# A change to a kernel

A Trainium2 kernel in raw Bass. Each change is traced through the code before it is run; then its result is given, and at the end why.

## The inputs

From the reference program:

~~~python
D_MODEL = 1024
BATCH = 1
SEQ = 512
DEPTH = 2
N_EVEN = (DEPTH + 1) // 2
N_ODD = DEPTH // 2
ALPHA = (2 * DEPTH) ** 0.25
BETA = (8 * DEPTH) ** -0.25
LN_EPS = 1e-5
SC_WIDTH = D_MODEL
SC_KERNEL = 3
SSM_INNER = D_MODEL
SSM_HEADDIM = 64
SSM_HEADS = SSM_INNER // SSM_HEADDIM
SSM_GROUPS = 2
SSM_STATE = 128
SSM_CONV = 4
SSM_CHUNK = 128
SSM_XBC = SSM_INNER + 2 * SSM_GROUPS * SSM_STATE
MIX0_IN = 3 * SC_WIDTH + SSM_INNER + SSM_XBC + SSM_HEADS
MIX0_OUT = SC_WIDTH + SSM_INNER
FOX_HEADS = 16
FOX_HEADDIM = D_MODEL // FOX_HEADS
FOX_WIDTH = FOX_HEADS * FOX_HEADDIM
FOX_IN = 3 * FOX_WIDTH + FOX_HEADS
FOX_BLOCK = 128
D_FF = 2816
FFN_KERNEL = 3
N_MIXERS = 2
N_ATTN_LAYERS = (DEPTH + N_MIXERS - 1) // N_MIXERS
N_GMLP_LAYERS = DEPTH // N_MIXERS
HEAD_DIM = 64
N_HEADS = D_MODEL // HEAD_DIM
N_KV_HEADS = N_HEADS // 4
KV_GROUP = N_HEADS // N_KV_HEADS
Q_WIDTH = N_HEADS * HEAD_DIM
KV_WIDTH = N_KV_HEADS * HEAD_DIM
QKV_WIDTH = Q_WIDTH + 2 * KV_WIDTH
GRID_W = 64
def setup_inputs(seed=0):
    out = dict(first_inputs(seed))
    for name, value in second_inputs(seed + 1).items():
        if name != "x":
            out[name + "_2"] = value
    return out
def setup_inputs(seed=0):
    import zlib
    import numpy as np
    out = dict(_drawn_inputs(seed))
    spreads = {}
    factors = {'ssm_conv_b': 8.0,
     'ssm_d': 3.624,
     'ssm_norm_g': 8.0,
     'ffn_conv_b': 8.0,
     'norm1_g_2': 3.237,
     'attn_q_norm_g_2': 8.0,
     'attn_k_norm_g_2': 8.0,
     'gmlp_b_in_2': 8.0,
     'gmlp_ln_g_2': 5.559,
     'gmlp_ln_b_2': 44.852,
     'gmlp_b_s_2': 5.918}
    for name, (base, spread) in spreads.items():
        noise = np.random.default_rng([zlib.crc32(name.encode()), seed]).standard_normal(out[name].shape)
        drawn = base * np.exp(spread * noise) if base else spread * noise
        out[name] = __import__('jax').numpy.asarray(drawn.astype(out[name].dtype))
    for name, factor in factors.items():
        out[name] = (out[name] * factor).astype(out[name].dtype)
    return out
~~~

## The kernel

This version passes the check below. Parts that the changes do not touch are left out, as marked.

~~~python
from contextlib import ExitStack
import numpy as np
import concourse.bass as bass
from concourse import mybir
F32 = mybir.dt.float32
F32R = mybir.dt.float32r
ALU = mybir.AluOpType
ACT = mybir.ActivationFunctionType
AX = mybir.AxisListType
P = 128
T = 512
NT = T // P
D = 1024
KD = D // P
HALF = 512
UNIT = 1024
RING = 4
# ... lines 18 to 20 left out
HD = 64
# ... lines 22 to 35 left out
TSLOTS = 8
QT = (0, 2, 3, 1)
# ... lines 38 to 41 left out
UNITS = [("xbc", 12), ("z", 8), ("scp", 16), ("scb", 8), ("out0", 16), ("up0", 44), ("dn0", 22),
         ("fqk", 16), ("fv", 8), ("fo", 8), ("up1", 44), ("dn1", 22), ("qkv", 12), ("o", 8),
         ("mu0", 32), ("md0", 32), ("gv", 24), ("gu", 24), ("go", 24), ("mu1", 32), ("md1", 32)]
U0 = {}
_n = 0
for _name, _k in UNITS:
    U0[_name] = _n
    _n += _k
TOTAL_UNITS = _n
NUNITS = dict(UNITS)
END = {k: U0[k] + NUNITS[k] for k in U0}
JIT = [("out0", 8), ("dn0", 11), ("fo", 4), ("dn1", 11), ("o", 4), ("md0", 16), ("go", 12), ("md1", 16)]
PAIRS = dict(JIT)
A0 = {}
_n = 0
for _name, _k in JIT:
# ... lines 58 to 63 stand in the diff
KEEP_START = (14, 24)
NRM_COUNT = {t: NRM_ORDER.index((t, 0)) + 1 for t in range(4)}
SMALL_AFTER, FORGET_AFTER, CUM_AFTER = 3, 8, 11
MIX = 24
TOK_AT, CUMS_AT = (0, 1, 2), 3
R_AT = (4, 9, 14, 19)
# ... lines 70 to 75 stand in the diff
    if e < 8:
        return [0] if e == 3 else [2 * e - 7, 2 * e - 6]
    return [e + 1] if e + 1 < NGM else []
def host_constants():
# ... lines 80 to 86 left out
    row = (t // 64 - (T // 64) // 2).astype(np.float32)
# ... lines 88 to 94 left out
    onehot = np.zeros((P, 16), np.float32)
# ... lines 96 to 98 left out
def build(nc, a, out):
    with ExitStack() as ctx:
        build_in(ctx, nc, a, out)
def build_in(ctx, nc, a, out):
# ... lines 103 to 108 left out
    def at(name, shape, offset, dt=F32):
        return nc.alloc_sbuf_tensor_at(name, shape, dt, offset=offset)
    def take(name, shape, dt=F32):
        words = int(np.prod(shape[1:]))
        t = at(name, shape, cursor[0], dt)
        cursor[0] += (4 * words + 31) // 32 * 32
        assert cursor[0] <= base + 4 * slab_words, (name, cursor[0] - base - 4 * slab_words)
        return t
# ... lines 117 to 120 left out
    xhi = take("xhi", [P, KD, T], F32R)
    xlo = take("xlo", [P, KD, T], F32R)
# ... lines 123 to 126 left out
    arena_at = cursor[0]
    ARENA = 86 * KB
    take("arena", [P, ARENA])
    def arena(name, shape, kb):
        assert kb * KB + int(np.prod(shape[1:])) <= ARENA, name
        return at(name, shape, arena_at + 1024 * kb)
    def scratch(name, shape, kb, dt=F32):
        assert kb * KB + int(np.prod(shape[1:])) <= 32 * KB, name
        return at(name, shape, xt_at + 1024 * kb, dt)
    def actmem(name, shape, kb):
        assert kb * KB + int(np.prod(shape[1:])) <= 16 * KB, name
        return at(name, shape, act_at + 1024 * kb)
    consts = take("consts", [P, 4, P])
    ident, tri, ones, cmask = (consts[:, i] for i in range(4))
    NTAB = 6
    tab = take("tab", [P, NTAB * P])
# ... lines 143 to 148 stand in the diff
    nscale = take("nscale", [P, 4, KD])
    stats = take("stats", [P, NT, 6, 6])
    mv = take("mv", [P, NT, 2])
    sumsq = take("sumsq", [P, NT, 2])
    std = take("std", [P, NT])
    rstd = take("rstd", [P, NT])
    std2 = take("std2", [P, NT])
# ... lines 156 to 159 left out
    ps = ctx.enter_context(nc.psum_tensor("ps", [P, 8, 512], F32))
    tabraw = arena("tabraw", [P, NTAB, P], 60)
    wf_raw = arena("wf_raw", [P, KD, 16], 84)
    ya_yb = arena("ya_yb", [P, 16, T], 0)
# ... lines 164 to 171 left out
    sm = actmem("sm", [P, 16, NT, 16], 12)
# ... lines 173 to 183 left out
    junk = scratch("junk", [P, D], 4)
# ... lines 185 to 188 left out
    gs = arena("gs", [P, 2, T], 52)
    acc = arena("acc", [P, 48, P], 56)
# ... lines 191 to 207 stand in the diff
    qr = arena("qr", [P, NT, 16, HD], 40)
    kr = arena("kr", [P, NT, 4, 2, HD], 56)
    q1raw = arena("q1raw", [P, NT, T], 64)
    v2 = arena("v2", [P, NT, 256], 72)
    cs = arena("cs", [P, NT, 2, HD], 76)
    qkg = arena("qkg", [P, 2, HD], 78)
    gcs = arena("gcs", [P, 2, NT, 2, HD], 80)
# ... lines 215 to 233 left out
    def sem(name):
        return ctx.enter_context(nc.semaphore(name))
    raw_in = [sem(f"raw_in{i}") for i in range(RING)]
    w_hi, w_lo = sem("w_hi"), sem("w_lo")
    unit_done = sem("unit_done")
    tile_done = sem("tile_done")
    a_hi, a_lo = sem("a_hi"), sem("a_lo")
    consts_in, small_in = sem("consts_in"), sem("small_in")
    ident_in, xa_in, xb_in = sem("ident_in"), sem("xa_in"), sem("xb_in")
    tab_zero, tab_in, tab_tp, tab_ready = sem("tab_zero"), sem("tab_in"), sem("tab_tp"), sem("tab_ready")
    prep = sem("prep")
    wf_hi, wf_lo, f_mm = sem("wf_hi"), sem("wf_lo"), sem("f_mm")
    narrow_mm, narrow_ev = sem("narrow_mm"), sem("narrow_ev")
    res_add, gated = sem("res_add"), sem("gated")
    stat_done, aggr_done, sq_done, std_done, rstd_done = (
        sem("stat_done"), sem("aggr_done"), sem("sq_done"), sem("std_done"), sem("rstd_done"))
    nrm_done, xt_tp, xt_ev, xt_hi, xt_lo = (
        sem("nrm_done"), sem("xt_tp"), sem("xt_ev"), sem("xt_hi"), sem("xt_lo"))
    gb_in, res_mul, res_done = sem("gb_in"), sem("res_mul"), sem("res_done")
    half_sq, rms_std, rms_rstd = sem("half_sq"), sem("rms_std"), sem("rms_rstd")
    xbc_aff, xbc_conv, xbc_silu = sem("xbc_aff"), sem("xbc_conv"), sem("xbc_silu")
    sc_h, sc_step, scb_done, z_done = sem("sc_h"), sem("sc_step"), sem("scb_done"), sem("z_done")
    dts, dta = sem("dt_dve"), sem("dt_act")
    tok_tp, tok_ev_a, tok_ev_d = sem("tok_tp"), sem("tok_ev_act"), sem("tok_ev_dve")
    cums_mm, ssd_cb, ssd_off, ssd_r, ssd_d, ssd_e, ssd_cbm, ssd_m, ssd_x, ssd_mm, ssd_y, ssd_prev = (
        sem(n) for n in ("cums_mm", "ssd_cb", "ssd_off", "ssd_r", "ssd_d", "ssd_e", "ssd_cbm", "ssd_m", "ssd_x", "ssd_mm",
                         "ssd_y", "ssd_prev"))
    gt_u, gt_sq, gt_std, gt_r, gt_n, gt_tp, gt_ev = (
        sem(n) for n in ("gate_u", "gate_sq", "gate_std", "gate_r", "gate_n", "gate_tp", "gate_ev"))
    ff_act, ff_dve = sem("ff_act"), sem("ff_dve")
# ... lines 264 to 270 stand in the diff
    at_rc, at_rv = sem("at_recip_copied"), sem("at_recip_value")
    q_sq, q_sum, q_std, q_step, v_ev, q1_copied, q1_sq, q1_step, bd_tp, bd_ev_a, bd_ev_d, qkg_in, q_tab = (
        sem(n) for n in ("q_sq", "q_sum", "q_std", "q_step", "v_ev", "q1_copied", "q1_sq", "q1_step", "build_tp",
                         "build_ev_act", "build_ev_dve", "qkg_in", "q_tab"))
    gate_out, gate_in = sem("gate_out"), sem("gate_in")
    relu_done, mlp_done = sem("relu_done"), sem("mlp_done")
    gu_ev, bb_in0, bb_in1, gv_add, gv_gelu, gv_stat, gv_aggr, gv_std, gv_rstd, gv_nrm = (
        sem(n) for n in ("gu_ev", "bb_in0", "bb_in1", "gv_add", "gv_gelu", "gv_stat", "gv_aggr", "gv_std",
                         "gv_rstd", "gv_nrm"))
    bb_in = [bb_in0, bb_in1]
    ws_in, bs_in, ws_tp, ws_ev, rs_mm, rs_ev, gm_mm, gm_k, gm_z, gm_uv = (
        sem(n) for n in ("ws_in", "bs_in", "ws_tp", "ws_ev", "rs_mm", "rs_ev", "gm_mm", "gm_k", "gm_z", "gm_uv"))
    out_in = sem("out_in")
# ... lines 284 to 327 left out
    def run(eng, n, body):
        q, r = divmod(n, RING)
        if q > 1:
            with eng.Fori(0, q) as i:
                for j in range(RING):
                    body(i * RING + j, j)
        else:
            for j in range(q * RING):
                body(j, j)
        for j in range(r):
            body(q * RING + j, j)
# ... lines 339 to 412 left out
    def _(sp):
# ... lines 414 to 450 left out
    def _(pool):
# ... lines 452 to 456 left out
            def step(ins):
                nonlocal n
                ins.then_inc(q1_step, 1)
                n += 1
# ... lines 461 to 494 left out
    def act_whi(act, start, e, j):
        u, s = start + e, (start + j) % RING
        if isinstance(u, int) and u >= LAST:
            return
        wait_raw(act, start, e, j)
        if not isinstance(u, int):
            act.wait_ge(unit_done, e + (start - RING + 1))
        elif u >= RING:
            act.wait_ge(unit_done, u - RING + 1)
        act.activation(whi[:, s], raw[:, s], ACT.Copy).then_inc(w_hi, 1)
    AHEAD = 3
    def bank_f(j):
        return 4 + j % 4
# ... lines 508 to 527 left out
    def act_xbc(act):
        S = U0["xbc"]
        def tap(e, j):
            if not isinstance(e, int) or e:
                act_whi(act, S + AHEAD, e, j)
            act.wait_ge(unit_done, e + (S + 1))
# ... lines 534 to 537 left out
        def silu(e, j):
            act.wait_ge(xbc_conv, e * 3 + 3)
            dst = xbcT[:, e:e + 1] if isinstance(e, int) else xbcT[:, bass.ds(e, 1)]
            act.activation(dst, cv0[:, j % 2:j % 2 + 1], ACT.Silu).then_inc(xbc_silu, 1)
# ... lines 542 to 550 left out
    def act_narrow(act, q):
        act.wait_ge(narrow_mm, q + 1)
        act.activation(narrow[0:16], ps[0:16, 1], ACT.Copy).then_inc(narrow_ev, 1)
    def act_soft_exp(act, s_dve, s_act):
        act.wait_ge(s_dve, 3)
        act.activation(sm[:, 3], sm[:, 2], ACT.Exp, scale=-1.0).then_inc(s_act, 1)
# ... lines 557 to 565 stand in the diff
            act.wait_ge(unit_done, S + 4 * h + 4)
            for t in range(NT):
                act.activation(zs[:, t, h * HALF:(h + 1) * HALF], ps[:, 4 * (1 - h) + t], ACT.Silu).then_inc(z_done, 1)
        for e in range(8):
            act_whi(act, S + AHEAD, e, e % 4)
# ... lines 571 to 574 left out
            if e == 3:
                act_soft_log(act, dts, dta)
                act.wait_ge(small_in, 16 * 5)
                act.activation(sm[:, 8, 0], small[:, 1], ACT.Exp).then_inc(dta, 1)
# ... lines 579 to 581 left out
    def act_mix(act):
        S = U0["scp"]
        for v in range(MIX):
            act_whi(act, S + AHEAD, v, v % 4)
            if v < 16 and v % 2:
                i, b = v // 4, v % 4 // 2
                act.wait_ge(unit_done, S + v + 1)
                if i:
# ... lines 590 to 595 stand in the diff
                t, r = divmod(g, 3)
                act.wait_ge(tok_tp, g + 1)
                if r < 2:
                    act.activation(xs_tok[:, t, r * HALF:(r + 1) * HALF], ps[:, g % 4], ACT.Copy).then_inc(tok_ev_a, 1)
                else:
                    act.activation(b_tok[:, t], ps[:, g % 4, 0:256], ACT.Copy).then_inc(tok_ev_a, 1)
        if v == CUMS_AT:
            act.wait_ge(dts, 15)
            act.activation(sm[:, 12], sm[:, 15], ACT.Exp).then_inc(dta, 1)
            act.activation(sm[:, 13], sm[:, 11], ACT.Exp).then_inc(dta, 1)
            act.activation(sm[:, 14], ps[:, 0, 64:128].rearrange("p (c h) -> p c h", c=NT), ACT.Exp).then_inc(dta, 1)
        if v in R_AT:
# ... lines 608 to 611 left out
            for h in range(HEADS):
                if h % 8 == 0:
                    act.wait_ge(ssd_r, 2 * c + h // 8 + 1)
                act.activation(mbuf[:, h], ps[:, h // 4, (h % 4) * P:(h % 4 + 1) * P], ACT.Relu, scale=-1.0,
                               bias=sm[:, 11, c, h:h + 1]).then_inc(ssd_d, 1)
            for g in range(2):
                m = mbuf[:, 8 * g:8 * g + 8]
                act.wait_ge(ssd_d, 16 * c + 8 * g + 8)
                act.activation(m, m, ACT.Exp, scale=-1.0).then_inc(ssd_e, 1)
        if v in Y_AT:
            c = Y_AT.index(v)
            act.wait_ge(gt_u, c + 1)
            for g in range(2):
                act.activation(ssd_sq[:, g], xs_tok[:, c, g * HALF:(g + 1) * HALF], ACT.Square,
# ... lines 626 to 633 stand in the diff
        step(3, 3, 0, 0)
        for k in range(KD):
            act.wait_ge(gt_tp, k + 1)
            act.activation(ya_yb[:, 8 + k], ps[:, 4 + k % 4], ACT.Copy, scale=col("normg", k)).then_inc(gt_ev, 1)
        act.wait_ge(gt_ev, 8)
    def act_first_splits(act, src):
        for m in range(2):
            act.activation(ahi[:, m], src[:, 2 * m:2 * m + 2], ACT.Copy).then_inc(a_hi, 1)
    def act_jit(act, name, src, after_h0=None, last=False, head=None):
        H, S, A = PAIRS[name], U0[name], A0[name]
        def split(m0, e, j, k0):
            k = k0 + e
            x = src[:, 2 * k:2 * k + 2] if isinstance(k, int) else src[:, bass.ds(e * 2 + 2 * k0, 2)]
            act.activation(ahi[:, (m0 + j) % 2], x, ACT.Copy).then_inc(a_hi, 1)
        def step(m0, k0, e, j, whi_too=True):
            if whi_too:
                act_whi(act, S + m0 + 1, e, j)
            act.wait_ge(unit_done, e + (S + m0 - 1))
            split(m0, e, j, k0)
        first = 2
        if head:
            head(act, split, step)
            first = 4
        else:
            split(0, 0, 0, 0)
            split(1, 0, 0, 1)
        run(act, H - first, lambda e, j: step(first, first, e, j))
        for e in range(3):
            step(H + e, e, 0, 0)
        if after_h0:
            after_h0()
        n = H - 3 - (1 if last else 0)
        if n:
            run(act, n, lambda e, j: step(H + 3, 3, e, j))
        if last:
            step(2 * H - 1, H - 1, 0, 0, whi_too=False)
# ... lines 670 to 687 left out
    def act_ffn(act, L):
        S, FA, FD = U0[f"up{L}"], 66 * L, 110 * L
        for lo, hi, ada in FFN_PARTS:
            if lo == 10:
                act_first_splits(act, hid_ff)
            with act.Fori(lo, hi) as i:
                for b in range(2):
                    pr = i * 2 + b
                    act_whi(act, S + AHEAD, i * RING + 2 * b, 2 * b)
                    act.wait_ge(unit_done, i * RING + (S + 2 * b + 1))
                    act.activation(gt[:, b], ps[:, bank_f(2 * b)], ACT.Identity, scale=col(f"cw{L}_2g", pr),
                                   bias=col(f"cb{L}g", pr)).then_inc(ff_act, 1)
# ... lines 700 to 707 left out
                    act.wait_ge(unit_done, i * RING + (S + 2 * b + 2))
                    if lo:
                        act.wait_ge(ff_dve, i * 10 + (FD + 5 * b - 5))
                    act.activation(ut[:, b], ps[:, bank_f(2 * b + 1)], ACT.Identity, scale=col(f"cw{L}_2u", pr),
                                   bias=col(f"cb{L}u", pr)).then_inc(ff_act, 1)
                    act.wait_ge(ff_dve, i * 10 + (FD + 5 * b + 2))
                    act.activation(gs[:, b], gt[:, b], ACT.Silu).then_inc(ff_act, 1)
# ... lines 715 to 726 stand in the diff
                act_soft_exp(act, fl_dve, fl_act)
            if e == FORGET_AFTER + 1:
                act_soft_log(act, fl_dve, fl_act)
    def act_attn(act, A, ptb, causal, hook=None, build=None):
        B, G = 64 * A, 32 * A
        def p_out(w):
            if w < 0:
                return
            N = (QT[w % 4] + 1) * P if causal else T
            act.wait_ge(at_tp, B + 2 * w + 1)
            if w >= 4:
                act.wait_ge(at_pv, G + w - 3)
            z = 2 * w % TSLOTS
            act.activation(ptb[:, z, 0:N], ps[:, TBANK, 0:N], ACT.Copy).then_inc(at_pt_a, 1)
        for g in range(32 + LAG):
            if hook:
                hook(g)
            p_out(g - LAG)
            if g < 32:
                N = (QT[g % 4] + 1) * P if causal else T
                act.wait_ge(at_max, G + g + 1)
                for n in (2 * g, 2 * g + 1):
                    if n >= PSLOTS:
                        act.wait_ge(at_tp, B + n - PSLOTS + 1)
                    act.activation(pbuf[:, n % PSLOTS, 0:N], ps[:, n % 4, 0:N], ACT.Exp, bias=rowst[:, 0, n:n + 1],
                                   accum_out=rowst[:, 1, n:n + 1]).then_inc(at_exp, 1)
            if build:
                build(g)
# ... lines 755 to 803 left out
    def act_qkv(act):
        S = U0["qkv"]
# ... lines 806 to 808 left out
        for e in range(13):
            if e < 12:
                act_whi(act, S + AHEAD, e, e % 4)
            if e in (4, 8):
# ... lines 813 to 823 left out
                act.activation(hsum[:, 1, :, 0:nh], hsum[:, 0, :, 0:nh], ACT.Sqrt, scale=1.0 / HD,
                               bias=eps_ln[:, 1:2]).then_inc(q_std, 1)
# ... lines 826 to 842 left out
    def act_mlp(act, L):
        S = U0[f"mu{L}"]
# ... lines 845 to 859 left out
    def act_gv(act):
        S = U0["gv"]
# ... lines 862 to 892 left out
    def act_gu(act):
        S = U0["gu"]
# ... lines 895 to 903 left out
    def ffn_head(L):
        def head(act, split, step):
# ... lines 906 to 911 left out
    def gate_head(s):
        def head(act, split, step):
# ... lines 914 to 918 left out
            if s == 0:
                act.wait_ge(at_o, 16)
# ... lines 921 to 923 left out
            act.wait_ge(unit_done, U0[("o", "md0", "go", "md1")[s]])
# ... lines 925 to 927 left out
    def _(act):
# ... lines 929 to 937 left out
        act_ln_tail(act, 0, "out0", a["ln_mix_g"][0:1], a["ln_mix_b"][0:1])
        act_xt(act, 1, lambda k: col("lnm0g", k), lambda k: col("lnm0b", k))
        act_ffn(act, 0)
        act_jit(act, "dn0", hid_ff, head=ffn_head(0))
        act_ln_tail(act, 1, "dn0", a["ln_ffn_g"][0:1], a["ln_ffn_b"][0:1])
        act.dma_start(wf_raw[:], w_fox[:, :, 3 * D:3 * D + 16]).then_inc(small_in, 16)
        act_xt(act, 2, lambda k: col("lnf0g", k), lambda k: col("lnf0b", k))
# ... lines 945 to 957 stand in the diff
        act_jit(act, "dn1", hid_ff, head=ffn_head(1))
        act_double_tail(act, 3, "dn1")
# ... lines 960 to 964 left out
        def beside(g):
            if g == 4:
                act_q1_std(act)
            if g == 28:
                act.wait_ge(at_o, 12)
                act_first_splits(act, oT2)
        act_attn(act, 1, ptb2, False, hook=beside, build=lambda g: act_build_at(act, g))
        for s, (name, src) in enumerate((("o", oT2), ("md0", hid_mlp), ("go", vg), ("md1", hid_mlp))):
# ... lines 973 to 980 left out
            def squares(h, r=r, s=s):
                act_square(act, s + 1, h, lambda t: act.wait_ge(res_add, 8 * r + 4 * h + t + 1))
# ... lines 983 to 992 left out
    def dve_x_first(dve):
        for k in range(KD):
            dve.wait_ge(xt_tp, k + 1)
            dve.tensor_copy(xhi[:, k], ps[:, k % 4]).then_inc(xt_hi, 1)
            dve.wait_ge(xt_hi, k + 1)
            dve.tensor_tensor(xlo[:, k], ps[:, k % 4], xhi[:, k].bitcast(F32), ALU.subtract).then_inc(xt_lo, 1)
    def dve_xt(dve, q, resid=None):
        for k in range(KD):
            dve.wait_ge(xt_ev, KD * (q - 1) + k + 1)
            dve.tensor_copy(xhi[:, k], xf[:, k % 2]).then_inc(xt_hi, 1)
            dve.wait_ge(xt_hi, KD * q + k + 1)
            dve.tensor_tensor(xlo[:, k], xf[:, k % 2], xhi[:, k].bitcast(F32), ALU.subtract).then_inc(xt_lo, 1)
            if resid is not None:
                dve_resid(dve, resid, k)
    def dve_xbc(dve):
        with dve.Fori(0, 3) as i:
            for j in range(4):
                c, src = cv0[:, j % 2], ps[:, bank_f(j)]
                dve.wait_ge(xbc_aff, i * 4 + (j + 1))
                for k in range(3):
                    d = k + 1
                    if k:
# ... lines 1015 to 1021 stand in the diff
            n[0] += 1
            dve.wait_ge(s_dve, n[0])
        dve.wait_ge(f_mm, base_mm)
        step(dve.tensor_tensor(sm[:, 0], ps[:, 0, 0:64].rearrange("p (c h) -> p c h", c=NT),
# ... lines 1026 to 1037 stand in the diff
        step(dve.tensor_tensor(sm[:, 7], sm[:, 7], sm[:, 3], ALU.mult))
        if positive:
            step(dve.scalar_tensor_tensor(dst, sm[:, 0], 0.0, sm[:, 7], ALU.max, ALU.add))
        else:
            step(dve.scalar_tensor_tensor(dst, sm[:, 0], 0.0, sm[:, 7], ALU.min, ALU.subtract))
        return n[0]
    def dve_scp(dve, v):
# ... lines 1045 to 1048 left out
        dve.tensor_tensor(pb[:, b], ps[:, bank_f(2 * b)], hb[:, b], ALU.mult).then_inc(sc_step, 1)
# ... lines 1050 to 1056 left out
    def dve_mix(dve):
        S = U0["scp"]
        for v in range(MIX):
# ... lines 1060 to 1065 stand in the diff
                    dve.wait_ge(sc_step, 33)
                dve.wait_ge(unit_done, S + v + 1)
                dve.tensor_tensor(ya_yb[:, e], ps[:, bank_f(e)], ya_yb[:, e], ALU.mult).then_inc(scb_done, 1)
    def bc_h(x):
        return x.unsqueeze(2).to_broadcast([P, 16, HD])
    def heads(x):
        return x.rearrange("p (h d) -> p h d", d=HD)
    def dve_ssd_at(dve, v):
        if v in TOK_AT:
            for g in range(4 * v + 1, 4 * v + 4, 2):
                t, r = divmod(g, 3)
                dve.wait_ge(tok_tp, g + 1)
                if r < 2:
                    dve.tensor_copy(xs_tok[:, t, r * HALF:(r + 1) * HALF], ps[:, g % 4]).then_inc(tok_ev_d, 1)
                else:
                    dve.tensor_copy(b_tok[:, t], ps[:, g % 4, 0:256]).then_inc(tok_ev_d, 1)
        if v == CUMS_AT:
            dve.wait_ge(cums_mm, 1)
            dve.tensor_copy(sm[:, 11], ps[:, 0, 0:64].rearrange("p (c h) -> p c h", c=NT)).then_inc(dts, 1)
# ... lines 1085 to 1139 left out
    def dve_gate_norm(dve):
# ... lines 1141 to 1147 left out
    def dve_first_splits(dve, name, src):
        for m in range(2):
            dve.wait_ge(a_hi, A0[name] + m + 1)
            dve.tensor_tensor(alo[:, m], src[:, 2 * m:2 * m + 2], ahi[:, m].bitcast(F32), ALU.subtract).then_inc(a_lo, 1)
    def dve_jit(dve, name, src, after_h0, head=None, head_at=2, done=0):
        H, A = PAIRS[name], A0[name]
        def step(m0, k0, e, j):
            dve.wait_ge(a_hi, e + (A + m0 + 1))
            x = src[:, 2 * (k0 + e):2 * (k0 + e) + 2] if isinstance(e, int) else src[:, bass.ds(e * 2 + 2 * k0, 2)]
            s = (m0 + j) % 2
            dve.tensor_tensor(alo[:, s], x, ahi[:, s].bitcast(F32), ALU.subtract).then_inc(a_lo, 1)
        first = done
        if head:
            for e in range(done, head_at):
                step(e, e, 0, 0)
            head(dve)
            first = head_at
        run(dve, H - first, lambda e, j: step(first, first, e, j))
        for e in range(2):
            step(H, 0, e, e)
        after_h0()
        run(dve, H - 2, lambda e, j: step(H + 2, 2, e, j))
# ... lines 1170 to 1180 left out
    def dve_ln_half0(dve, r, name):
        dve.wait_ge(unit_done, U0[name] + PAIRS[name])
        if r:
            dve.wait_ge(res_done, 4 * r)
        for t in range(NT):
            dve_ln_tile(dve, r, 0, t)
# ... lines 1187 to 1232 left out
    def dve_resid(dve, r, k):
        def scale(t):
# ... lines 1235 to 1256 left out
        for lo, hi, ada in FFN_PARTS:
# ... lines 1258 to 1285 left out
    def dve_mod(dve, L):
        for b in range(12):
            dve.wait_ge(mod_tp, 12 * L + b + 1)
            dve.tensor_reduce(modc[:, L, 4 * b:4 * b + 4], ps[:, 4 + b % 4].rearrange("p (m n) -> p m n", n=P), AX.X,
                              ALU.add).then_inc(mod_sum, 1)
# ... lines 1291 to 1322 stand in the diff
            dve.wait_ge(at_r, 8 * A + pr + 1)
            dve.tensor_copy(rinv_t[:], ps[:, RBANK]).then_inc(at_rc, 1)
            dve.wait_ge(at_pv, G + 4 * pr + 4)
            dve.wait_ge(at_rc, 8 * A + pr + 1)
            dve.tensor_tensor(oT[:, pr], ps[:, OBANK], rinv_t[:], ALU.mult).then_inc(at_o, 1)
        for g in range(32 + LAG):
            if hook:
                hook(g)
            if g < 32:
                N = (QT[g % 4] + 1) * P if causal else T
                dve.wait_ge(at_s, G + g + 1)
                dve.tensor_reduce(rowst[:, 0, 2 * g:2 * g + 2], ps[:, 2 * (g % 2):2 * (g % 2) + 2, 0:N], AX.X, ALU.max,
                                  negate=True).then_inc(at_max, 1)
            w = g - LAG
            if w >= 0:
                N = (QT[w % 4] + 1) * P if causal else T
                dve.wait_ge(at_tp, B + 2 * w + 2)
                if w >= 4:
                    dve.wait_ge(at_pv, G + w - 3)
                z = 2 * w % TSLOTS
                dve.tensor_copy(ptb[:, z + 1, 0:N], ps[:, TBANK + 1, 0:N]).then_inc(at_pt_d, 1)
            if g % 4 == 1 and g > 4:
                pr = g // 4 - 1
                dve.wait_ge(at_exp, B + 8 * pr + 8)
                dve.reciprocal(rowst[:, 2, 8 * pr:8 * pr + 8], rowst[:, 1, 8 * pr:8 * pr + 8]).then_inc(at_rv, 1)
                if pr:
                    dve.wait_ge(at_r, 8 * A + pr)
                dve.wait_ge(at_rv, 8 * A + pr + 1)
                dve.tensor_copy(rdup[:].rearrange("p i (b d) -> p (i b) d", d=HD),
                                rowst[:, 2, 8 * pr:8 * pr + 8].unsqueeze(2).to_broadcast([P, 8, HD])).then_inc(at_rinv, 1)
            if g % 4 == 2 and g > 4:
                pv_out(g // 4 - 1)
        pv_out(7)
# ... lines 1356 to 1420 left out
                def step(ins):
                    nonlocal n
                    ins.then_inc(q_step, 1)
                    n += 1
# ... lines 1425 to 1459 left out
    def dve_gm(dve):
        S = U0["gv"]
# ... lines 1462 to 1509 left out
    def _(dve):
# ... lines 1511 to 1515 left out
        dve.tensor_tensor(wf_lo_t[:], wf_raw[:], wf_hi_t[:].bitcast(F32), ALU.subtract).then_inc(wf_lo, 1)
        dve.wait_ge(tab_ready, 2)
        dve_xbc(dve)
        assert dve_soft(dve, dts, dta, 1, small[:, 0], True, sm[:, 9]) == 12
        dve.wait_ge(dta, 3)
        dve.scalar_tensor_tensor(sm[:, 10], sm[:, 9], -1.0, sm[:, 8, 0].unsqueeze(1).to_broadcast([P, NT, 16]),
                                 ALU.mult, ALU.mult).then_inc(dts, 1)
# ... lines 1523 to 1529 stand in the diff
        dve.wait_ge(ff_dve, 110)
        dve_jit(dve, "dn0", hid_ff, lambda: dve_ln_half0(dve, 1, "dn0"), head=lambda dve: dve_mod(dve, 0), head_at=4, done=2)
        dve_ln_tail(dve, 1, "dn0")
# ... lines 1533 to 1543 stand in the diff
        dve.wait_ge(ff_dve, 220)
        dve_jit(dve, "dn1", hid_ff, lambda: dve_ln_half0(dve, 3, "dn1"), head=lambda dve: dve_mod(dve, 1), head_at=4, done=2)
        dve.wait_ge(mod_done, 2)
# ... lines 1547 to 1554 left out
        def beside(g):
            if g == 3:
                dve_q1_sums(dve)
            if g == 5:
                dve_q1_rstd(dve)
            if g == 29:
                dve_first_splits(dve, "o", oT2)
        dve_attn(dve, 1, oT2, ptb2, False, hook=beside)
# ... lines 1563 to 1582 left out
        for _ in range(n):
# ... lines 1584 to 1620 left out
    def pe_f(pe, name, freed, q=None, first=(), after=None):
        S, n = U0[name], NUNITS[name]
# ... lines 1623 to 1683 left out
    def pe_t_unit(pe, start, e, j, bank0, lh, ll, first, blocks=None):
        slot = (start + j) % RING
        pe.wait_ge(w_lo, e + (start + 1))
        wh = whi[:, slot].rearrange("p (k n) -> p k n", k=2)
        wl = wlo[:, slot].rearrange("p (k n) -> p k n", k=2)
        for k in range(2):
            if blocks is not None:
                pe.wait_ge(xt_lo, blocks + k + 1)
            for t in range(NT):
                out = ps[:, bank0 + t]
                st = first and k == 0
                c = slice(t * P, (t + 1) * P)
                pe.matmul(out, lh[:, k, c], wh[:, k], start=st, stop=False, skip_group_check=True)
# ... lines 1697 to 1709 stand in the diff
            pe.wait_ge(w_lo, u + 1)
            pe.wait_ge(a_lo, a_pair + i + 1)
            wh = whi[:, u % RING].rearrange("p (k n) -> p k n", k=2)
            wl = wlo[:, u % RING].rearrange("p (k n) -> p k n", k=2)
            out, c = ps[:, bank0 + t], slice(t * P, (t + 1) * P)
# ... lines 1715 to 1718 left out
            if t == NT - 1:
                ins.then_inc(unit_done, 1)
# ... lines 1721 to 1724 left out
        if q:
            for t in range(0 if q == 4 else 1, NT):
                pe_xt_tile(pe, q, t)
                if t == 1:
                    pe.wait_ge(res_add, 8 * q - 3)
                pe_busy(pe, KEEP_BUSY[t])
    def pe_t_jit(pe, name, free, mid=None, head=None, q=None):
        H, S, A = PAIRS[name], U0[name], A0[name]
# ... lines 1733 to 1762 left out
    def pe_z(pe):
        S = U0["z"]
# ... lines 1765 to 1773 left out
    def pe_mix(pe):
        S = U0["scp"]
# ... lines 1776 to 1847 left out
    def pe_gate_tp(pe, k0):
        if k0 == 0:
            pe.wait_ge(scb_done, 8)
# ... lines 1851 to 1857 left out
    def pe_forget(pe, e):
# ... lines 1859 to 1862 left out
        if e == CUM_AFTER:
            pe_cum(pe)
    def pe_cum(pe):
        pe.wait_ge(fl_dve, 12)
        for t in range(NT):
            for i in range(t + 1):
# ... lines 1869 to 1875 stand in the diff
            pe.wait_ge(at_pt_a, G + g + 1)
            pe.wait_ge(at_pt_d, G + g + 1)
            if i == 0 and pr:
                pe.wait_ge(at_o, 8 * A + pr)
            if causal:
                i = QT[i]
# ... lines 1882 to 1887 left out
        def spread(pr):
            pe.wait_ge(at_rinv, 8 * A + pr + 1)
            if build:
                pe.wait_ge(bd_ev_a, K_BUILDS + min(pr + 1, 8 - Q_FIRST))
            for i in range(NT):
                q = QT[i] if causal else i
# ... lines 1894 to 1904 stand in the diff
                    if w:
                        pe.wait_ge(at_pt_d if b else at_pt_a, G + w)
                    for c in range(QT[w % 4] + 1 if causal else NT):
                        ins = pe.transpose(ps[:, TBANK + b, c * P:(c + 1) * P],
                                           pbuf[:, (2 * w + b) % PSLOTS, c * P:(c + 1) * P], ident)
# ... lines 1910 to 1912 left out
                if w % 4 == 0:
                    spread(w // 4 - 1)
# ... lines 1915 to 1926 stand in the diff
        if g == 1:
            pe.wait_ge(bd_ev_d, Q_FIRST)
# ... lines 1929 to 1939 left out
    def pe_qkv(pe):
        S = U0["qkv"]
# ... lines 1942 to 1945 left out
        pe.wait_ge(res_add, 32)
# ... lines 1947 to 1988 left out
    def pe_gm(pe):
        S, SU = U0["gv"], U0["gu"]
# ... lines 1991 to 2028 left out
        for e in range(NGM):
# ... lines 2030 to 2037 left out
            ins.then_inc(unit_done, 1)
# ... lines 2039 to 2041 left out
    def _(pe):
# ... lines 2043 to 2047 left out
        pe_mix(pe)
        pe_t_jit(pe, "out0", q=1, free=lambda h: ((ssd_y, 14),) if h == 0 else ((gt_ev, 8),),
                 mid=lambda pe: pe_gate_tp(pe, 0), head=lambda pe: pe_gate_tp(pe, 4))
# ... lines 2051 to 2063 stand in the diff
        pe_t_jit(pe, "dn1", q=4, free=lambda h: ((xt_ev, 24),) if h == 0 else ((mod_done, 2),),
                 head=lambda pe: pe_mod(pe, 1))
        pe_qkv(pe)
        pe_attn(pe, 1, ptb2, False, scores_gqa, lambda h, c: v2[:, c, (h // 4) * HD:(h // 4 + 1) * HD],
                build=lambda g: pe_build_at(pe, g))
        pe_t_jit(pe, "o", q=5, free=lambda h: ((at_exp, 128),) if h == 0 else ((at_o, 16), (at_pt_a, 64), (at_pt_d, 64)))
# ... lines 2070 to 2075 left out
def kernel(**inputs):
# ... lines 2077 to 2079 left out
    consts, cs, onehot = host_constants()
# ... lines 2081 to 2089 left out
~~~

## The check

Each version is built for the chip and then run in the instruction-level simulator with its race detector on. The run must end, and the outputs must be finite and agree with the reference within bounds. A version can fail by a data race, a semaphore race, a deadlock, NaN or inf, wrong values, a read of memory that it has not written, or a refusal by the build. The simulator fills memory that was never written with NaN and refuses most reads of bytes that still belong to an earlier tile.

## Change 1, to the kernel above

~~~diff
--- before.py
+++ after.py
@@ -58,6 +58,7 @@
     A0[_name] = _n
     _n += 2 * _k
 K_BUILDS, Q_FIRST, Q1_STEPS = 4, 2, 20
+EARLY = 2
 GU_SLOTS = 4
 NRM_ORDER = ((0, 0), (1, 0), (0, 1), (2, 0), (3, 0), (1, 1), (2, 1), (3, 1))
 KEEP_BUSY = (0, 18, 0, 16)
@@ -70,6 +71,7 @@
 CB_AT = (5, 10, 15, 20)
 OFF_IN_AT = (6, 11, 16, 21)
 Y_AT = (7, 12, 17, 21)
+SPLIT_AT = 22
 def spatial_after(e):
     if e < 3:
         return []
@@ -143,6 +145,7 @@
     wf_hi_t = take("wf_hi_t", [P, KD, 16], F32R)
     wf_lo_t = take("wf_lo_t", [P, KD, 16], F32R)
     onehot = take("onehot", [P, 16])
+    hot = take("hot", [P, 16], F32R)
     small = take("small", [P, 4, 16])
     modc = take("modc", [P, 2, 48])
     ccol = take("ccol", [P, KD])
@@ -191,17 +194,17 @@
     gb3 = arena("gb3", [P, 2, D], 44)
     ADA_N = 6 * D // 4
     adaraw = [actmem("adaraw0", [P, ADA_N], 8), arena("adaraw1", [P, ADA_N], 80)]
-    qh = arena("qh", [P, 16, T], 0)
-    kh = arena("kh", [P, 16, T], 32)
+    qk_at = lambda name, kb: at(name, [P, KD, T], arena_at + 1024 * kb, F32R)
+    qhi, qlo, khi, klo = qk_at("qhi", 0), qk_at("qlo", 16), qk_at("khi", 32), qk_at("klo", 48)
     vtok = arena("vtok", [P, NT, D], 64)
-    cumx = actmem("cumx", [P, T], 10)
+    cumx = at("cumx", [P, T], arena_at + 1024 * 80, F32R)
     ident_r = scratch("ident_r", [P, P], 16, F32R)
     cmask_r = scratch("cmask_r", [P, P], 17, F32R)
-    oT1 = scratch("oT1", [P, KD, T], 0)
+    oT1 = arena("oT1", [P, KD, T], 16)
     rinv_t = scratch("rinv_t", [P, T], 18)
     rdup = at("rdup", [P, NT, P], arena_at + 1024 * 84)
     pbuf = scratch("pbuf", [P, PSLOTS, T], 20)
-    ptb1 = actmem("ptb1", [P, TSLOTS, T], 0)
+    ptb1 = scratch("ptb1", [P, TSLOTS, T], 0)
     qT = arena("qT", [P, 8, T], 0)
     kT = arena("kT", [P, 4, T], 16)
     oT2 = arena("oT2", [P, KD, T], 24)
@@ -264,7 +267,8 @@
     ada_in = [sem("ada_in0"), sem("ada_in1")]
     ada_acc, mod_tp, mod_sum, mod_done = sem("ada_acc"), sem("mod_tp"), sem("mod_sum"), sem("mod_done")
     fl_dve, fl_act, cum_mm, aug = sem("fl_dve"), sem("fl_act"), sem("cum_mm"), sem("aug")
-    fqk_ev, fv_ev, mask_ready = sem("fqk_ev"), sem("fv_ev"), sem("mask_ready")
+    fqk_hi, fqk_lo, fv_ev, fv_ev_a, mask_ready = (
+        sem(n) for n in ("fqk_hi", "fqk_lo", "fv_ev", "fv_ev_act", "mask_ready"))
     at_s, at_max, at_exp, at_rinv, at_tp, at_pt_a, at_pt_d, at_pv, at_r, at_o = (
         sem(n) for n in ("at_scores", "at_max", "at_exp", "at_rinv", "at_tp", "at_pt_act", "at_pt_dve", "at_pv",
                          "at_recip", "at_o"))
@@ -557,9 +561,13 @@
     def act_soft_log(act, s_dve, s_act):
         act.wait_ge(s_dve, 4)
         act.activation(sm[:, 7], sm[:, 4], ACT.Ln).then_inc(s_act, 1)
-    def act_plain(act, name):
-        S, n = U0[name], NUNITS[name]
-        run(act, n, lambda e, j: act_whi(act, S + AHEAD, e, j))
+    def act_fv(act):
+        S = U0["fv"]
+        for e in range(8):
+            act_whi(act, S + AHEAD, e, e % RING)
+            if e == 6:
+                act.activation(ident_r[:], ident, ACT.Copy).then_inc(mask_ready, 1)
+                act.activation(cmask_r[:], cmask, ACT.Copy).then_inc(mask_ready, 1)
     def act_z(act):
         S = U0["z"]
         def silu(h):
@@ -590,6 +598,9 @@
                     act.wait_ge(sc_step, 8 * i + 4 * b - 6)
                 act.activation(hb[:, b], ps[:, bank_f(v)], ACT.Copy).then_inc(sc_h, 1)
             act_ssd_at(act, v)
+            if v == SPLIT_AT:
+                act.wait_ge(scb_done, 4)
+                act_first_splits(act, ya_yb)
     def act_ssd_at(act, v):
         if v in TOK_AT:
             for g in range(4 * v, 4 * v + 4, 2):
@@ -626,8 +637,6 @@
                                accum_out=sumsq[:, c, g:g + 1]).then_inc(gt_sq, 1)
     def act_out0_head(act, split, step):
         act.wait_ge(scb_done, 8)
-        split(0, 0, 0, 0)
-        split(1, 0, 0, 1)
         act.wait_ge(gt_sq, 8)
         act.activation(mv[:], sumsq[:], ACT.Sqrt, scale=1.0 / HALF, bias=eps_ln[:, 0:1]).then_inc(gt_std, 1)
         step(2, 2, 0, 0)
@@ -715,12 +724,10 @@
     def act_fox_qk(act):
         S = U0["fqk"]
         for e in range(16):
-            dst, scale = (qh, HD ** -0.5) if e < 8 else (kh, 1.0)
+            dst, scale = (qhi, HD ** -0.5) if e < 8 else (khi, 1.0)
             act_whi(act, S + AHEAD, e, e % RING)
             act.wait_ge(unit_done, S + e + 1)
-            for b in range(2):
-                r, h = slice(64 * b, 64 * b + 64), 2 * (e % 8) + b
-                act.activation(dst[r, h:h + 1], ps[r, bank_f(e):bank_f(e) + 1], ACT.Copy, scale=scale).then_inc(fqk_ev, 1)
+            act.activation(dst[:, e % 8], ps[:, bank_f(e)], ACT.Copy, scale=scale).then_inc(fqk_hi, 1)
             if e == SMALL_AFTER:
                 act_narrow(act, 1)
             if e == FORGET_AFTER:
@@ -945,13 +952,22 @@
         act.wait_ge(small_in, 16 * 6)
         act.activation(wf_hi_t[:], wf_raw[:], ACT.Copy).then_inc(wf_hi, 1)
         act_fox_qk(act)
-        act_plain(act, "fv")
-        act.wait_ge(unit_done, END["fv"])
-        act.activation(ident_r[:], ident, ACT.Copy).then_inc(mask_ready, 1)
-        act.activation(cmask_r[:], cmask, ACT.Copy).then_inc(mask_ready, 1)
-        act_attn(act, 0, ptb1, True)
-        act.wait_ge(at_o, 8)
-        act_jit(act, "fo", oT1)
+        act_fv(act)
+        def beside_fox(g):
+            if g == EARLY:
+                act.wait_ge(unit_done, END["fv"])
+                for t in range(2):
+                    act.activation(vtok[:, t, HALF:], ps[:, 4 + t], ACT.Copy).then_inc(fv_ev_a, 1)
+            if g == 28:
+                act.wait_ge(at_o, 4)
+                act_first_splits(act, oT1)
+        def fo_head(act, split, step):
+            act.wait_ge(at_o, 6)
+            step(2, 2, 0, 0)
+            act.wait_ge(at_o, 8)
+            step(3, 3, 0, 0)
+        act_attn(act, 0, ptb1, True, hook=beside_fox)
+        act_jit(act, "fo", oT1, head=fo_head)
         act_ln_tail(act, 2, "fo", a["ln_mix_g"][1:2], a["ln_mix_b"][1:2])
         act_xt(act, 3, lambda k: col("lnm1g", k), lambda k: col("lnm1b", k))
         act_ffn(act, 1)
@@ -1015,7 +1031,7 @@
                         dve.wait_ge(xbc_conv, i * 12 + (3 * j + k))
                     dve.scalar_tensor_tensor(c[:, d:], src[:, :T - d], col("ssmw", i * 4 + (12 * (2 - k) + j)), c[:, d:],
                                              ALU.mult, ALU.add).then_inc(xbc_conv, 1)
-    def dve_soft(dve, s_dve, s_act, base_mm, bias, positive, dst):
+    def dve_soft(dve, s_dve, s_act, base_mm, bias, positive, dst, beside=None):
         n = [0]
         def step(ins):
             ins.then_inc(s_dve, 1)
@@ -1026,12 +1042,16 @@
                                bias.unsqueeze(1).to_broadcast([P, NT, 16]), ALU.add))
         step(dve.tensor_scalar(sm[:, 1], sm[:, 0], -1.0, None, ALU.mult))
         step(dve.tensor_tensor(sm[:, 2], sm[:, 0], sm[:, 1], ALU.max))
+        if beside:
+            beside(0)
         dve.wait_ge(s_act, 1)
         step(dve.tensor_scalar(sm[:, 4], sm[:, 3], 1.0, None, ALU.add))
         step(dve.tensor_scalar(sm[:, 5], sm[:, 4], -1.0, None, ALU.add))
         step(dve.tensor_scalar(sm[:, 6], sm[:, 5], 0.0, None, ALU.is_equal))
         step(dve.tensor_tensor(sm[:, 5], sm[:, 5], sm[:, 6], ALU.add))
         step(dve.reciprocal(sm[:, 5], sm[:, 5]))
+        if beside:
+            beside(1)
         dve.wait_ge(s_act, 2)
         step(dve.tensor_tensor(sm[:, 7], sm[:, 7], sm[:, 6], ALU.add))
         step(dve.tensor_tensor(sm[:, 7], sm[:, 7], sm[:, 5], ALU.mult))
@@ -1060,6 +1080,9 @@
             if v < 16 and v % 2:
                 dve_scp(dve, v)
             dve_ssd_at(dve, v)
+            if v == SPLIT_AT:
+                dve.wait_ge(scb_done, 4)
+                dve_first_splits(dve, "out0", ya_yb)
             if v >= 16:
                 e = v - 16
                 if e == 0:
@@ -1291,32 +1314,29 @@
         dve.wait_ge(mod_sum, 12 * (L + 1))
         dve.tensor_tensor(modc[:, L], modc[:, L], tab[:, TAB["adab"] + 48 * L:TAB["adab"] + 48 * L + 48], ALU.add
                           ).then_inc(mod_done, 1)
+    def dve_fox_lo(dve, e):
+        hi, lo, scale = (qhi, qlo, HD ** -0.5) if e < 8 else (khi, klo, 1.0)
+        dve.wait_ge(fqk_hi, e + 1)
+        dve.scalar_tensor_tensor(lo[:, e % 8], ps[:, bank_f(e)], scale, hi[:, e % 8].bitcast(F32), ALU.mult, ALU.subtract
+                                 ).then_inc(fqk_lo, 1)
+    def dve_fox_hot(dve):
+        dve.memset(cumx[:].bitcast(F32), 0.0).then_inc(aug, 1)
+        dve.tensor_copy(hot[:], onehot[:]).then_inc(aug, 1)
     def dve_fox_aug(dve):
-        for x in (qh, kh):
-            for par, r in ((0, 64), (1, 0)):
-                dve.memset(x[r:r + 64, par::2], 0.0).then_inc(aug, 1)
-        dve.wait_ge(fl_dve, 12)
         dve.wait_ge(cum_mm, 1)
+        dve.wait_ge(aug, 2)
         cum = ps[0:16, 1]
-        for r in range(0, P, 32):
-            dve.tensor_scalar(cumx[r:r + 16], cum, 1.0 if r % 64 else -1.0, None, ALU.mult).then_inc(aug, 1)
-        dve.wait_ge(aug, 8)
-        for par, r in ((0, 64), (1, 0)):
-            def rows16(x, r0):
-                return x[r0:r0 + 16, par::2]
-            hot = lambda r0: onehot[r0:r0 + 16, par::2].unsqueeze(2).to_broadcast([16, 8, T])
-            cumb = lambda r0: cumx[r0:r0 + 16].unsqueeze(1).to_broadcast([16, 8, T])
-            dve.tensor_copy(rows16(kh, r), cumb(r)).then_inc(aug, 1)
-            dve.memset(rows16(kh, r + 32), 1.0).then_inc(aug, 1)
-            dve.tensor_copy(rows16(qh, r), hot(r)).then_inc(aug, 1)
-            dve.tensor_tensor(rows16(qh, r + 32), cumb(r + 32), hot(r + 32), ALU.mult).then_inc(aug, 1)
-    AUG = 16
-    def dve_fv(dve):
-        S = U0["fv"]
-        for h in range(2):
-            dve.wait_ge(unit_done, S + 4 * h + 4)
-            for t in range(NT):
-                dve.tensor_copy(vtok[:, t, h * HALF:(h + 1) * HALF], ps[:, 4 * h + t]).then_inc(fv_ev, 1)
+        for r in (0, 64):
+            dve.tensor_scalar(cumx[r:r + 16], cum, -1.0, None, ALU.mult).then_inc(aug, 1)
+        dve.wait_ge(aug, 4)
+        for r in (0, 64):
+            dve.scalar_tensor_tensor(cumx[r + 32:r + 48], cum, -1.0, cumx[r:r + 16].bitcast(F32), ALU.mult, ALU.subtract
+                                     ).then_inc(aug, 1)
+    AUG = 6
+    def dve_fv(dve, h, tiles):
+        dve.wait_ge(unit_done, U0["fv"] + 4 * h + 4)
+        for t in tiles:
+            dve.tensor_copy(vtok[:, t, h * HALF:(h + 1) * HALF], ps[:, 4 * h + t]).then_inc(fv_ev, 1)
     def dve_attn(dve, A, oT, ptb, causal, hook=None):
         B, G = 64 * A, 32 * A
         def pv_out(pr):
@@ -1523,7 +1543,7 @@
         dve.wait_ge(dts, 13)
         dve.memset(mv[:], 0.0).then_inc(sc_step, 1)
         dve_mix(dve)
-        dve_jit(dve, "out0", ya_yb, lambda: dve_ln_half0(dve, 0, "out0"), head=dve_gate_norm)
+        dve_jit(dve, "out0", ya_yb, lambda: dve_ln_half0(dve, 0, "out0"), head=dve_gate_norm, done=2)
         dve_ln_tail(dve, 0, "out0")
         dve_xt(dve, 1, resid=0)
         dve_ffn(dve, 0)
@@ -1533,11 +1553,24 @@
         dve_xt(dve, 2, resid=1)
         dve.wait_ge(wf_hi, 2)
         dve.tensor_tensor(wf_lo_t[:], wf_raw[:], wf_hi_t[:].bitcast(F32), ALU.subtract).then_inc(wf_lo, 1)
-        assert dve_soft(dve, fl_dve, fl_act, 2, small[:, 3], False, sm[:, 9]) == 12
+        dve_fox_hot(dve)
+        for e in range(FORGET_AFTER):
+            dve_fox_lo(dve, e)
+        assert dve_soft(dve, fl_dve, fl_act, 2, small[:, 3], False, sm[:, 9],
+                        beside=lambda n: dve_fox_lo(dve, FORGET_AFTER + n)) == 12
+        for e in range(FORGET_AFTER + 2, CUM_AFTER + 1):
+            dve_fox_lo(dve, e)
         dve_fox_aug(dve)
-        dve_fv(dve)
-        dve_attn(dve, 0, oT1, ptb1, True)
-        dve_jit(dve, "fo", oT1, lambda: dve_ln_half0(dve, 2, "fo"))
+        for e in range(CUM_AFTER + 1, 16):
+            dve_fox_lo(dve, e)
+        dve_fv(dve, 0, range(NT))
+        def beside_fox(g):
+            if g == EARLY:
+                dve_fv(dve, 1, (2, 3))
+            if g == 29:
+                dve_first_splits(dve, "fo", oT1)
+        dve_attn(dve, 0, oT1, ptb1, True, hook=beside_fox)
+        dve_jit(dve, "fo", oT1, lambda: dve_ln_half0(dve, 2, "fo"), done=2)
         dve_ln_tail(dve, 2, "fo")
         dve_xt(dve, 3, resid=2)
         dve_ffn(dve, 1)
@@ -1697,13 +1730,20 @@
                 pe.matmul(out, lh[:, k, c], wl[:, k], start=False, stop=False, skip_group_check=True)
                 ins = pe.matmul(out, ll[:, k, c], wh[:, k], start=False, stop=False, skip_group_check=True)
         ins.then_inc(unit_done, 1)
-    def pe_t_x(pe, name, halves, free):
-        S = U0[name]
-        for h in range(halves):
-            for s, v in free(h):
-                pe.wait_ge(s, v)
+    def pe_fv(pe):
+        S = U0["fv"]
+        for h in range(2):
+            if h == 0:
+                pe.wait_ge(aug, AUG)
+            else:
+                pe.wait_ge(fqk_lo, 16)
             for j in range(4):
-                pe_t_unit(pe, S + 4 * h, j, j, 4 * (h % 2), xhi[:, 2 * j:2 * j + 2], xlo[:, 2 * j:2 * j + 2], j == 0)
+                if h and j == 3:
+                    pe.wait_ge(fv_ev, 4)
+                    pe.wait_ge(mask_ready, 2)
+                    for g in range(EARLY):
+                        scores_fox(pe, g).then_inc(at_s, 1)
+                pe_t_unit(pe, S + 4 * h, j, j, 4 * h, xhi[:, 2 * j:2 * j + 2], xlo[:, 2 * j:2 * j + 2], j == 0)
     def pe_t_tail(pe, u0, a_pair, bank0, q):
         for t, i in ((0, 0), (1, 0), (0, 1), (1, 1), (2, 0), (2, 1), (3, 0), (3, 1)):
             u, s = u0 + i, (a_pair + i) % 2
@@ -1869,7 +1909,7 @@
                 ins = pe.matmul(ps[0:16, 1, t * P:(t + 1) * P], sm[:, 9, i], tri if i == t else ones,
                                 start=i == 0, stop=i == t)
         ins.then_inc(cum_mm, 1)
-    def pe_attn(pe, A, ptb, causal, scores, v_of, build=None):
+    def pe_attn(pe, A, ptb, causal, scores, v_of, build=None, begun=0):
         B, G = 64 * A, 32 * A
         def weigh(g):
             pr, i = g // 4, g % 4
@@ -1894,11 +1934,14 @@
                 ins = pe.transpose(ps[:, RBANK, q * P:(q + 1) * P], rdup[:, i], ident)
             ins.then_inc(at_r, 1)
         for g in range(32 + LAG + 1):
-            if g < 32:
+            if begun <= g < 32:
                 if g >= 2:
                     pe.wait_ge(at_exp, B + 2 * g - 2)
                 scores(pe, g).then_inc(at_s, 1)
             w = g - LAG
+            if w == 0 and not A:
+                pe.wait_ge(fv_ev_a, 2)
+                pe.wait_ge(fv_ev, 6)
             if 0 <= w < 32:
                 pe.wait_ge(at_exp, B + 2 * w + 2)
                 for b in range(2):
@@ -1915,12 +1958,17 @@
             if build:
                 build(g)
     def scores_fox(pe, g):
-        i = QT[g % 4]
-        N = (i + 1) * P
-        for b in range(2):
-            h, bank = 2 * (g // 4) + b, 2 * (g % 2) + b
-            pe.matmul(ps[:, bank, 0:N], qh[:, h, i * P:N], kh[:, h, 0:N], start=True, stop=False)
-            ins = pe.matmul(ps[:, bank, i * P:N], ident_r[:], cmask_r[:], start=False, stop=True)
+        p, i = g // 4, QT[g % 4]
+        N, q = (i + 1) * P, slice(i * P, (i + 1) * P)
+        halves = tuple((slice(64 * b, 64 * b + 64), 2 * (g % 2) + b) for b in range(2))
+        for l, x in ((qhi, khi), (qhi, klo), (qlo, khi)):
+            for r, bank in halves:
+                pe.matmul(ps[:, bank, 0:N], l[r, p, q], x[r, p, 0:N], start=l is qhi and x is khi, stop=False)
+        for b, (r, bank) in enumerate(halves):
+            pe.matmul(ps[:, bank, 0:N], hot[r, 2 * p + b:2 * p + b + 1].to_broadcast([64, P]), cumx[r, 0:N], start=False, stop=False)
+        for n in range(2):
+            for b, (r, _) in enumerate(halves):
+                ins = pe.matmul(ps[:, halves[b ^ n][1], i * P:N], ident_r[r], cmask_r[r], start=False, stop=n == 1)
         return ins
     def scores_gqa(pe, g):
         p, i = divmod(g, 4)
@@ -2051,13 +2099,10 @@
         pe_f(pe, "up0", lambda i, j: (ff_dve, i * 10 + (5 * (j // 2) - 10 + 2 + 2 * (j % 2))), q=1, first=((res_add, 8),))
         pe_t_jit(pe, "dn0", q=2, free=lambda h: ((xt_ev, 8),) if h == 0 else ((mod_done, 1),),
                  head=lambda pe: pe_mod(pe, 0))
-        pe_f(pe, "fqk", lambda i, j: (fqk_ev, i * 8 + (2 * j - 6)), q=2, first=((res_add, 16),),
+        pe_f(pe, "fqk", lambda i, j: (fqk_lo, i * 4 + (j - 3)), q=2, first=((res_add, 16),),
              after=lambda e: pe_forget(pe, e))
-        pe_t_x(pe, "fv", 2, lambda h: ((aug, 8),) if h == 0 else ((fqk_ev, 32),))
-        pe.wait_ge(fv_ev, 8)
-        pe.wait_ge(aug, AUG)
-        pe.wait_ge(mask_ready, 2)
-        pe_attn(pe, 0, ptb1, True, scores_fox, lambda h, c: vtok[:, c, h * HD:(h + 1) * HD])
+        pe_fv(pe)
+        pe_attn(pe, 0, ptb1, True, scores_fox, lambda h, c: vtok[:, c, h * HD:(h + 1) * HD], begun=EARLY)
         pe_t_jit(pe, "fo", q=3, free=lambda h: ((at_exp, 64),) if h == 0 else ((at_pt_a, 32), (at_pt_d, 32), (at_o, 8)))
         pe_f(pe, "up1", lambda i, j: (ff_dve, i * 10 + (110 + 5 * (j // 2) - 10 + 2 + 2 * (j % 2))), q=3,
              first=((res_add, 24),))
~~~

### Trace

1. The hunks in order.
- Constants: `EARLY = 2`, `SPLIT_AT = 22`.
- Memory: `hot` (64 bytes per partition); `qhi, qlo, khi, klo` at arena 0, 16, 32, 48 KB; `cumx` at arena 80; `oT1` at arena 16; `ptb1` at scratch 0.
- Semaphores: `fqk_hi`, `fqk_lo`, `fv_ev_a` are new; `fqk_ev` goes.
- ACT: `act_plain` becomes `act_fv` with earlier masks; splits move into mix; `act_fox_qk` writes whole 128-row pairs; `beside_fox` and `fo_head` are new.
- DVE: `dve_soft` gets `beside`; `dve_fox_lo`, `dve_fox_hot`, a new `dve_fox_aug`, `AUG = 6`; `dve_fv` per half and tile; `done=2` for out0 and fo.
- PE: `pe_fv` with early scores, `begun`, new `scores_fox`, new `pe_f` wait for fqk.

2. fqk banks. Unit e uses bank 4+e%4. ACT writes hi and incs `fqk_hi`; DVE waits `fqk_hi` e+1, reads the same bank, incs `fqk_lo`. ACT and DVE therefore do not meet in the bank. PE waits `i * 4 + (j - 3)` = e-3: unit 4 wants 1, unit 9 wants 6, unit 15 wants 12. That is exactly the release of e-4. DVE order is 0..7, then 8 and 9 inside `dve_soft`, 10..11, 12..15, so the count matches the index.

3. Can the interleave lock? ACT at e=8 issues hi 8 and then waits `fl_dve` 3. DVE does lo 0..7, steps 1..3, then lo 8 (`fqk_hi` 9, already issued). It waits `fl_act` 1, does steps 4..8, then lo 9, which needs ACT's e=9. The printed ACT order puts the hi of e=9 before `act_soft_log`, whose `fl_dve` 4 is met. PE unit 9 needs `fqk_lo` 6. `pe_cum`, after unit 11, waits `fl_dve` 12, which needs only `fqk_hi` 10. Lo 10 and 11 need units up to 11, finished before `pe_cum`. Then `cum_mm` releases the aug part. No cycle.

4. Aug count and bytes. `dve_fox_hot` gives 2, two `tensor_scalar` give 4, two `scalar_tensor_tensor` give 6 = `AUG`. The memset covers all 128 rows of `cumx`; rows 0-15 and 64-79 hold rounded -cum, and rows 32-47 and 96-111 the remainder -cum - hi. `hot` is written on all rows. The old code read `onehot` at rows 0, 32, 64 and 96, so a K=64 product over hot rows 0-63 sums hi and lo for head 2p+b. The DVE op has one PSUM and one SBUF input, so the two-SBUF-inputs rule is not touched. The removed `fl_dve` 12 wait is covered by `cum_mm`, since `pe_cum` itself waits for it.

5. Is the score still right? The old one added cum_q - cum_k. The new one adds only -cum_k. The cum_q term is constant along a score row; the row max from `tensor_reduce` and the sum from `accum_out` use the same scores, so it cancels. The products hi·hi + hi·lo + lo·hi give the split precision; qlo uses the same scale. `start` is true only for (qhi, khi), once per bank.

6. The mask: `ident_r[r], cmask_r[r]` with K=64. For n=0 bank b gets half b; for n=1 the other bank gets it. Both banks get rows 0-63 and 64-127, so the mask is whole. Is the ordering sound? Row tile 64 writes bank 1 and then row tile 0 writes bank 1. The Trainium skill's PSUM page says two TensorE writes from different row tiles into one bank and quadrant can collide. Here they follow each other with no wait. On silicon this is a real exposure. Whether the simulator treats in-order PE writes that way is not settled by the printed lines; the TensorE page says matmuls start and complete in program order. This stays open as a risk.

7. Does `pe_fv` free banks correctly? h=0 writes banks 0-3 after `aug` 6, so the cum read in bank 1 is over, and bank 0's read precedes `fl_dve` 12. h=1 writes 4-7 after `fqk_lo` 16. Early scores g=0,1 take banks 0-3 after `fv_ev` 4, the four DVE copies of h=0. `begun=EARLY` skips them later; g=2 waits `at_exp` 2. Counts of `at_s` remain 32.

8. Masks written earlier. Scratch is 32 KB at `xt_at`; its definition is left out, but the size equals xhi plus xlo, so aliasing is assumed. Then `ident_r` and `cmask_r` (16, 17 KB) lie in xlo[:,0]. Last reader: fv unit 4 (h=1, j=0). At e=6 `act_whi` has u=S+9 and waits `unit_done` S+6, so units 0..5 are complete. Closed. PE waits `mask_ready` 2 before fv unit 7; ACT needs only S+6 for that, so no lock.

9. pbuf under the same assumption: slots 0,1 at 20-24 KB are xlo[2:4], slots 2,3 are xlo[4:6]; their units j=1,2 precede the early scores on PE, and `at_s` is on a completing matmul. Slots 4,5 are xlo[6:8], read by unit 7; they are written at g=2, after the hook's `act.wait_ge(unit_done, END["fv"])`. `ptb1` over xhi is written after `at_tp`, hence after unit 7. Closed.

10. vtok second half. ACT copies t=0,1 from banks 4,5, DVE t=2,3 from banks 6,7, disjoint. PE waits `fv_ev_a` 2 and `fv_ev` 6 at w==0, before any transpose. `LAG` is left out. With LAG 2 or 3 both hooks at g=2 run before `p_out(0)`, so no cycle; LAG 1 would lock. Six pbuf slots (32-20 KB at 2 KB each) fit a lag of 2, though this does not prove it.

11. `oT1` at arena 16 is the same bytes as `qlo`. oT1[:,pr] is 16+2pr KB, equal to qlo[:,pr]. `pv_out(pr)` waits `at_pv` 4pr+4; weighing group 4pr+3 follows scores of that group, the last reader of qlo[:,pr]. Later pairs are untouched.

12. `cumx` at arena 80 shares bytes with `adaraw1` (80-86). Layer 0's use ended before `mod_done` 1, reached in DVE's own stream. Layer 1's load must already spare `rdup` at 84, which lives longer than cumx. The load lines are left out. `wf_raw` at 84 does not meet 80-82.

13. fo splits. ACT at g=28 waits `at_o` 4 (pv_out(3) runs at DVE g=18) and splits oT1[0:4]; DVE at g=29 makes alo. `fo_head` waits 6 for oT1[4:6] and 8 for oT1[6:8]; `first=4=H`, so no extra run. fv's `act_whi` covers fo units 0..2 and the steps continue with 3 and 4. DVE `done=2` leaves two steps. ptb1 has left actmem, so ahi/alo are free of it, should they alias.

14. out0 splits at v=22. They need ya_yb[0:4], written with `scb_done` 1..4 at v=16..19. If actmem is ahi/alo, alo[:,1] covers `sm`. ACT at v=21 waits `gt_u` 4, after chunk 3's output, before issuing `a_hi`; DVE's own reads precede in its stream. DVE then waits `a_hi` 2, which ACT issues without needing DVE past v=21 or the start of v=22. `dve_jit` with `head_at=2, done=2` does no double split. The head's old splits are removed, so `a_hi` still totals the same. Other readers of that memory are in left-out lines.

15. Weighing. No printed count or alias fails. The riskiest accesses are pbuf slots 4,5 over xlo[6:8], closed by the g=2 `unit_done` wait, and the cross-row-tile mask writes of step 6, which are not closed by a semaphore. If a failure comes, a PSUM conflict there or a hidden alias is likeliest. The forecast is a pass.

Verdict before the run: it passes the check (chance of passing: 79 in 100).

### Result

The version failed with a data race.

~~~text
PsumBankConflict: PSUM bank conflict (core 0): PE WRITE(ps) and the earlier PE WRITE(ps) both use PSUM bank 1, partitions 0-31, and nothing orders them: the earlier instruction is PE instruction #4130 and engine PE is only synchronized with PE instructions through #4096. PSUM collision: two Tensor Engine matmuls from different row tiles (stationary operands at SBUF partitions 64 and 0, tiling mode 64x128) write the same PSUM bank quadrant (partitions 0-127 and 0-127) without ordering. The PE array runs different row tiles of one tiling mode concurrently; on trn2 this is NRT error 1004 (PSUM_COLLISION) at 4 or more fp32 columns per matmul and silently wrong sums at 1-2 columns.
Prior Instruction I-12560 :  PE Matmult out=[dt.float32@ps_set+512:[[4096, 128], [1, 128]]] in=[dt.float32r@cmask_r_117_set+8192:[[128, 64], [1, 128]], dt.float32r@ident_r_116_set+8192:[[128, 64], [1, 128]]] start_tensor_calc=False stop_tensor_calc=False tile_size=(64, 128) tile_position=(64, 0) 
Current Instruction I-12561 :  PE Matmult out=[dt.float32@ps_set+512:[[4096, 128], [1, 128]]] in=[dt.float32r@cmask_r_117_set:[[128, 64], [1, 128]], dt.float32r@ident_r_116_set:[[128, 64], [1, 128]]] start_tensor_calc=False stop_tensor_calc=True tile_size=(64, 128) tile_position=(0, 0) 
~~~

## Trying a fix

Step 6 found this. Prior I-12560 (#4130) is its `n=0`, `b=1` mask write; current I-12561 is `n=1`, `b=0`, both into bank 1 at g=0. The repair must give each bank its whole mask without an unordered second row tile of the 64x128 mode.

~~~diff
--- before.py
+++ after.py
@@ -1967,7 +1967,6 @@
         for b, (r, bank) in enumerate(halves):
             pe.matmul(ps[:, bank, 0:N], hot[r, 2 * p + b:2 * p + b + 1].to_broadcast([64, P]), cumx[r, 0:N], start=False, stop=False)
-        for n in range(2):
-            for b, (r, _) in enumerate(halves):
-                ins = pe.matmul(ps[:, halves[b ^ n][1], i * P:N], ident_r[r], cmask_r[r], start=False, stop=n == 1)
+        for _, bank in halves:
+            ins = pe.matmul(ps[:, bank, i * P:N], ident_r[:], cmask_r[:], start=False, stop=True)
         return ins
     def scores_gqa(pe, g):
~~~

Every 64-row product now keeps one row tile per bank: rows 0-63 for the even bank, rows 64-127 for the odd one. The mask is one 128-row product per bank, as before the change, and `at_s` still gets one increment per group. The remaining risk is the switch from 64-row to 128-row mode inside one bank; the message limits the conflict to one tiling mode. A fault in later, so far unreached code is the other risk. Chance of passing: 82 in 100.

The patched version passed the check.

The run confirms that the patched version has neither the bank conflict nor a later fault that the check finds; the patched version was not run on a chip. The patch cures the fault: in `scores_fox` no bank now gets writes from two 64-row tiles. It gives up only the half-height mask products, two full-height matmuls replacing four. The operand split, the early scores and the new aliases stay, and no printed line shows another place to mend.

## Why change 1 failed

The deciding rule is in the message and on the PSUM page of the Trainium skill: different row tiles of one tiling mode may not write one bank and quadrant unordered, and software has to keep them apart.

Before the change both the score product and the mask in `scores_fox` spanned all 128 partitions, so it wrote no bank from two row tiles.

The fault is one of the chip too: the message gives error 1004 at 4 or more fp32 columns per matmul, and these write 128.

The trace in hindsight. Step 6 reached the exact pair, "Row tile 64 writes bank 1 and then row tile 0 writes bank 1", and cited the right rule. It then left the matter open because "matmuls start and complete in program order".

That order does not separate the writes. The TensorE page of the Trainium skill shows matmuls on different row groups overlapping, with starts about 4 ns apart, and the PSUM page leaves the synchronising to software. The printed `ident_r[r]`, the index `halves[b ^ n][1]` and the absence of any wait between the four matmuls were enough to forecast this failure.

Step 15 then weighed a certain adjacency as a mere risk and forecast a pass. Its other named risk, the `pbuf` slots over `xlo`, is not what the message reports, and the patched version passes with that code unchanged.

To carry over. When a K=128 matmul is split into partition halves, list row tile and PSUM bank for each matmul in issue order: two different row tiles of one tiling mode writing one bank and quadrant with no ordering between them is a collision, and TensorE program order does not excuse it.
